# A change to a kernel

A Trainium2 kernel in Tile. Each change is traced through the code before it is run; then its result is given, and at the end why.

## The inputs

From the reference program:

~~~python
D_MODEL = 1024
BATCH = 1
SEQ = 512
DEPTH = 1
GRID_W = 64
CTX_LEN = 256
CONV_W = 1024
CONV_K = 3
N_HEADS = 16
HEAD_DIM = 64
ATTN_W = N_HEADS * HEAD_DIM
WIN_ROWS_MAX = 8
WIN_COLS = 16
ROPE_BASE = 10000.0
EPS = 1e-6
N_BRANCH = 2
IN_SIZES = [CONV_W] * 4 + [ATTN_W] * 4 + [D_MODEL] * N_BRANCH
IN_COLS = sum(IN_SIZES)
K_OFF = 4 * CONV_W + ATTN_W
V_END = 4 * CONV_W + 3 * ATTN_W
kernel_name = "hybrid_gated_conv_neighbourhood_attn_block"
_drawn_inputs = setup_inputs
def setup_inputs(seed: int = 0) -> dict:
    key = jax.random.key(seed)
    ks = jax.random.split(key, 16)
    f32 = jnp.float32
    nrm = lambda k, shape, s: jax.random.normal(k, shape, f32) * s
    return {
        "x": nrm(ks[0], (BATCH, SEQ, D_MODEL), 1.0),
        "c": nrm(ks[1], (BATCH, D_MODEL), 1.0),
        "ctx": nrm(ks[2], (BATCH, CTX_LEN, D_MODEL), 1.0),
        "c_ctx": nrm(ks[3], (D_MODEL,), 1.0),
        "w_mod": nrm(ks[4], (DEPTH, D_MODEL, 3 * D_MODEL), D_MODEL ** -0.5),
        "b_mod": nrm(ks[5], (DEPTH, 3 * D_MODEL), 0.02),
        "pre_g": 1.0 + nrm(ks[6], (DEPTH, D_MODEL), 0.05),
        "post_g": 1.0 + nrm(ks[7], (DEPTH, D_MODEL), 0.05),
        "w_in": nrm(ks[8], (DEPTH, D_MODEL, IN_COLS), D_MODEL ** -0.5),
        "conv_w": nrm(ks[9], (DEPTH, CONV_K, CONV_W), CONV_K ** -0.5),
        "conv_b": nrm(ks[10], (DEPTH, CONV_W), 0.02),
        "rpb": nrm(ks[11], (DEPTH, N_HEADS, 2 * WIN_ROWS_MAX - 1, 2 * WIN_COLS - 1), 0.1),
        "w_out_conv": nrm(ks[12], (DEPTH, CONV_W, D_MODEL), CONV_W ** -0.5),
        "w_out_attn": nrm(ks[13], (DEPTH, ATTN_W, D_MODEL), ATTN_W ** -0.5),
        "w_o": nrm(ks[14], (DEPTH, D_MODEL, D_MODEL), D_MODEL ** -0.5),
    }
def setup_inputs(seed=0):
    import zlib
    import numpy as np
    out = dict(_drawn_inputs(seed))
    spreads = {}
    factors = {'conv_b': 8.0, 'rpb': 8.0}
    for name, (base, spread) in spreads.items():
        noise = np.random.default_rng([zlib.crc32(name.encode()), seed]).standard_normal(out[name].shape)
        drawn = base * np.exp(spread * noise) if base else spread * noise
        out[name] = __import__('jax').numpy.asarray(drawn.astype(out[name].dtype))
    for name, factor in factors.items():
        out[name] = (out[name] * factor).astype(out[name].dtype)
    return out
~~~

## The kernel

This version passes the check below. Parts that the changes do not touch are left out, as marked.

~~~python
import math
from contextlib import ExitStack
import concourse.bass as bass
import concourse.tile as tile
from concourse import mybir
from concourse.masks import make_identity
from concourse._compat import with_exitstack
F32 = mybir.dt.float32
F32R = mybir.dt.float32r
AF = mybir.ActivationFunctionType
ALU = mybir.AluOpType
AX = mybir.AxisListType
P = 128
D = 1024
KT = 8
S = 512
C = 256
EPS = 1e-6
NPAIR = 8
PG, QG, BM, CW, CB = 0, 8, 16, 40, 64
@with_exitstack
def layer(ctx: ExitStack, tc, xp, ctxt, ctxT, cc, wmod, small, wfirst, win, wout, wo, rel, tab, out):
    nc = tc.nc
    const = ctx.enter_context(tc.tile_pool(name="const", bufs=1))
    hp = ctx.enter_context(tc.tile_pool(name="hp", bufs=1, reuse_waits="tile"))
    wp = ctx.enter_context(tc.tile_pool(name="wp", bufs=2))
    cv = ctx.enter_context(tc.tile_pool(name="cv", bufs=2))
    pp = ctx.enter_context(tc.tile_pool(name="pp", bufs=1, space=bass.MemoryType.PSUM))
    dr = ctx.enter_context(tc.tile_pool(name="dr", bufs=1, space=bass.MemoryType.DRAM))
    class Banks:
        def __init__(self, *tags):
            self.tags, self.n = tags, 0
        def __call__(self):
            self.n += 1
            return pp.tile([P, S], F32, name="ps", tag=f"bank{self.tags[self.n % len(self.tags)]}")
    sp = const.tile([P, 72], F32, name="sp")
    ident = const.tile([P, P], F32, name="ident")
    make_identity(nc, ident)
    eps = const.tile([P, 1], F32, name="eps")
    hcv = const.tile([P, 32], F32, name="hcv")
    cosin = const.tile([P, 2, S], F32, name="cosin")
    gains = const.tile([P, KT], F32, name="gains")
    th = [hp.tile([P, 2, S], F32R, name=f"h{k}") for k in range(KT)]
    hx = [t[:, 0] for t in th], [t[:, 1] for t in th]
    thc = [hp.tile([P, 2, 2, C], F32R, name=f"hc{i}") for i in range(4)]
    hcs = [thc[k // 2][:, k % 2] for k in range(KT)]
    hc = [t[:, 0] for t in hcs], [t[:, 1] for t in hcs]
    usc = [dr.tile([P, S], F32, name=f"usc{j}") for j in range(KT)]
    csc = dr.tile([1, D], F32, name="csc")
    asc = [dr.tile([P, 2, S], F32, name=f"asc{g}") for g in range(2)]
    def split(H, L, src, scale=None, pinned=False):
        if scale is None:
            cast = nc.scalar.copy(H, src)
            if pinned:
                tc.keep_in_program_order(cast)
            nc.vector.tensor_sub(L, src, H.bitcast(F32))
        else:
            nc.scalar.mul(H, src, scale)
            nc.vector.scalar_tensor_tensor(
                out=L, in0=src, scalar=scale, in1=H.bitcast(F32), op0=ALU.mult, op1=ALU.subtract
            )
    def wtile(shape):
        return wp.tile(shape, F32R, name="w", bufs=4)
    ring = wp.tile([P, 6, S], F32, name="ring", bufs=1)
    turn = [0]
    class Chunk:
        def __init__(self, src):
            self.raws = []
            for i in range(2):
                at = 2 * (turn[0] % 3)
                turn[0] += 1
                for o in range(2):
                    nc.sync.dma_start(ring[:, at + o], src[:, 2 * i + o])
                self.raws.append(ring[:, at:at + 2].rearrange("p u (k c) -> p u k c", k=4))
        def split(self, pinned=False):
            t = [wtile([P, 4, 2, 256]) for _ in range(2)]
            for x, raw in zip(t, self.raws):
                H, L = (x[:, :, y].rearrange("p k (u c) -> p k u c", u=2) for y in range(2))
                split(H, L, raw.rearrange("p u k c -> p k u c"), pinned=pinned)
            k = range(KT)
            return tuple([t[i // 4][:, i % 4, y] for i in k] for y in range(2)) + ([t[i // 4][:, i % 4] for i in k],)
        def first(self, keep=False):
            (b11, b12), (b21, b22) = self.b = [(r[:, 0], r[:, 1]) for r in self.raws]
            t, sums = (wtile([P, 2, 2, 4, P]) for _ in range(2))
            split(t[:, 0, 0], t[:, 0, 1], b11)
            nc.vector.tensor_add(b11, b11, b12)
            split(sums[:, 0, 0], sums[:, 0, 1], b11)
            split(t[:, 1, 0], t[:, 1, 1], b21)
            nc.vector.tensor_add(b11, b11, b22)
            split(sums[:, 1, 0], sums[:, 1, 1], b11)
            self.keep = keep
            if not keep:
# ... lines 93 to 96 left out
        def second(self):
            t, last = (wtile([P, 2, 2, 4, P]) for _ in range(2))
            (_, b12), (b21, b22) = self.b
            if self.keep:
                split(last[:, 1, 0], last[:, 1, 1], b12)
                nc.vector.tensor_add(b12, b12, b22)
            for n, x, b in (("T3", t[:, 0], b12), ("T4", t[:, 1], b21), ("B22", last[:, 0], b22)):
                split(x[:, 0], x[:, 1], b)
                self.B[n] = x
            self.B["B12"] = last[:, 1]
    behind = None
    class Chunks:
        def __init__(self, srcs):
            self.srcs, self.n, self.ahead, self.raw = srcs, 0, {}, {}
        def load(self, n):
            if n < len(self.srcs) and n not in self.ahead and n not in self.raw:
                self.raw[n] = Chunk(self.srcs[n][0])
                if behind is None:
                    self.ready(n)
                else:
                    behind[self.srcs[n][1] == "v"].append(lambda: self.ready(n))
        def ready(self, n):
            if n in self.raw:
                c, kind = self.raw.pop(n), self.srcs[n][1]
                self.ahead[n] = c.first(kind == "qk") if kind and kind != "v" else c.split(kind == "v")
        def __call__(self):
            self.load(self.n)
            self.ready(self.n)
            self.n += 1
            w = self.ahead[self.n - 1]
            if isinstance(w, Chunk):
                w.second()
            else:
                self.load(self.n)
            return w
        def more(self):
            self.load(self.n)
    def step_T(ps, w, u, m, k):
        (H, L, _), (mH, mL) = w, m
        cs = slice(u * P, (u + 1) * P)
        nc.tensor.matmul(ps, lhsT=H[k][:, cs], rhs=mH[k], start=k == 0, stop=False)
        nc.tensor.matmul(ps, lhsT=H[k][:, cs], rhs=mL[k], start=False, stop=False)
        nc.tensor.matmul(ps, lhsT=L[k][:, cs], rhs=mH[k], start=False, stop=k == KT - 1)
    def proj_T(ps, w, u, m):
        for k in range(KT):
            step_T(ps, w, u, m, k)
    def proj_N(ps, w, m, ts):
        (H, _, both), (mH, mL) = w, m
        for k in range(KT):
            nc.tensor.matmul(
                ps, lhsT=mH[k][:, ts], rhs=both[k].rearrange("p a c -> p (a c)"), start=k == 0, stop=False,
                skip_group_check=True,
            )
        for k in range(KT):
            nc.tensor.matmul(
                ps[:, :256], lhsT=mL[k][:, ts], rhs=H[k], start=False, stop=k == KT - 1, skip_group_check=True
            )
    def unit2(w):
        if isinstance(w, Chunk):
            b = w.B["B12"], w.B["B22"]
            return [[b[k // 4][:, y, k % 4] for k in range(KT)] for y in range(2)]
        return [[x[:, P:] for x in y] for y in w[:2]]
    def proj_c(ps, w):
        H, L = unit2(w)
        for k in range(KT):
            nc.tensor.matmul(
                ps, lhsT=H[k], rhs=hcs[k].rearrange("p a c -> p (a c)"), start=k == 0, stop=False,
                skip_group_check=True,
            )
        for k in range(KT):
            nc.tensor.matmul(
                ps[:, :C], lhsT=L[k], rhs=hc[0][k], start=False, stop=k == KT - 1, skip_group_check=True
            )
    def summed(ps):
        t = cv.tile([P, S], F32, name="ta")[:, :256]
        nc.scalar.copy(t, ps[:, 256:])
        nc.vector.tensor_add(t, t, ps[:, :256])
        return t
    def qk(p):
        return win[16 + 4 * (p // 2) + p % 2]
    def vz(g, i):
        return win[16 + 4 * g + 2 + i]
    plan = [
        [("qk", 1), ("cx", 4), ("bz", 4)],
        [("qk", 2), ("v", 1)],
        [("qk", 3), ("zb", 0), ("cx", 5)],
        [("qk", 4), ("v", 2), ("bz", 5)],
        [("qk", 5), ("zb", 1), ("cx", 6)],
        [("qk", 6), ("v", 3), ("bz", 6)],
        [("qk", 7), ("zb", 2), ("cx", 7)],
        [("bz", 7), ("g", 0), ("g", 1)],
    ]
    where = {
        "qk": qk, "v": lambda g: vz(g, 0), "zb": lambda g: vz(g, 1), "g": lambda j: win[32 + j],
        "cx": lambda j: win[2 * j], "bz": lambda j: win[2 * j + 1],
    }
    def paired(n, i):
        return n == "g" or n == "v" and i == 1 or n == "qk" and i in (1, 2, 3, 4, 6) or n == "zb" and i < 3 or n in ("cx", "bz") and i > 3
    order = [(win[i], False) for i in range(8)] + [(qk(0), False), (vz(0, 0), False)]
    order += [(where[n](i), n if paired(n, i) else False) for f in plan for n, i in f] + [(vz(3, 1), paired("zb", 3))]
    merge = ["g2", "g3", "y0", "g4", "y1", "g5", "y2", "g6", "y3", "g7", "y4", "y5", "y6", "y7"]
    order += [(win[32 + int(m[1])], paired("g", int(m[1]))) if m[0] == "g" else (wout[int(m[1])], False) for m in merge]
    chunk = Chunks(order)
    padded = const.tile([P, S + 16], F32, name="cs")
# ... lines 201 to 203 left out
    def margins():
        nc.scalar.copy(padded[:, 1:8], cs[:, 504:511])
        nc.scalar.copy(padded[:, S + 8:S + 15], cs[:, 1:8])
    def conv_in(psc, psx):
        nc.scalar.copy(cs, psc)
        nc.vector.tensor_mul(cs, cs, psx)
        margins()
    def conv_out(j, psb, psz):
        y = cv.tile([P, S], F32, name="ta")
        def cw(i):
            return hcv[:, 8 * i + j:8 * i + j + 1]
# ... lines 215 to 219 left out
        z = cv.tile([P, S], F32, name="tb")
# ... lines 221 to 225 left out
    def block(i, j):
        h = hx
        ks, ts = slice(4 * i, 4 * i + 4), slice(256 * j, 256 * j + 256)
        return [[x[:, ts] for x in y[ks]] for y in h]
    A11, A12, A22 = block(0, 0), block(1, 0), block(1, 1)
    blocks_h = {}
    def product(ps, act, w, start):
        for k in range(4):
            for x, y, o in ((0, 0, 0), (0, 1, 1), (1, 0, 2)):
                nc.tensor.matmul(
                    ps, lhsT=w[:, x, k], rhs=act[y][k], start=start and k + o == 0, stop=k == 3 and o == 2,
                    skip_group_check=True,
                )
    def pair(c1, c2, w=None):
        w = w or chunk().B
        a, b, e = (pj()[:, :256] for _ in range(3))
        first, second = slice(0, 256), slice(256, S)
        product(a, A11, w["B11"], True)
        nc.scalar.copy(c1[:, first], a)
        product(b, A12, w["B21"], True)
        product(e, blocks_h["X1"], w["T1"], True)
        nc.scalar.copy(c2[:, second], e)
        product(a, blocks_h["S2"], w["T2"], False)
# ... lines 249 to 251 left out
        yield
        product(b, A22, w["T4"], True)
        product(a, blocks_h["S3"], w["T3"], False)
        nc.scalar.copy(c1[:, second], a)
# ... lines 256 to 261 left out
    def both_units():
        return [cv.tile([P, S], F32, name="tc", bufs=3) for _ in range(2)]
    def conv_pairs(j):
        c, x = both_units()
        yield from pair(c, x)
        nc.vector.tensor_mul(cs, c, x)
        margins()
        yield
        b, z = both_units()
        yield from pair(b, z)
        conv_out(j, b, z)
        yield
    def conv(j):
        w = chunk()
        psc = unit(w, 0)
        yield
        conv_in(psc, unit(w, 1))
        yield
        w = chunk()
        psb = unit(w, 0)
        yield
        conv_out(j, psb, unit(w, 1))
        yield
    pj = Banks(0, 1, 2, 3, 4, 5)
    def unit(w, i, m=hx):
        ps = pj()
        proj_T(ps, w, i, m)
        return ps
    def block_sums():
# ... lines 291 to 293 left out
        for k in range(4):
            a, b = (cv.tile([P, S], F32, name="tc", bufs=3) for _ in range(2))
# ... lines 296 to 302 left out
            for x, names, tag in ((a, ("S2", "S3"), f"u{k}"), (b, ("S4", "X1"), ("a2", "a3", "s0", "s1")[k])):
                t = hp.tile([P, 2, S], F32R, name=f"{names[0]}{k}", tag=tag)
                split(t[:, 0], t[:, 1], x)
                for n, ts in zip(names, (h0, h1)):
                    for y in range(2):
                        blocks_h[n][y].append(t[:, y, ts])
            yield
    with ExitStack() as p0:
        st = p0.enter_context(tc.tile_pool(name="st", bufs=1, reuse_waits="tile"))
        cb = st.tile([P, 2, D], F32, name="cb")
        def load_x(src, i, n, tag, pool, bufs=1):
            xt = pool.tile([P, D], F32, name=n, tag=tag, bufs=bufs)
            nc.sync.dma_start(xt, src[i * P:(i + 1) * P])
            return xt
        tps = Banks(6, 7)
        slabs = {}
        def load_slab(k):
            for j in (8 + k, k):
                slabs[j] = st.tile([P, D], F32, name="wm", bufs=6)
                nc.sync.dma_start(slabs[j], wmod[j])
        cols = {}
        def condition(k, v, halves=(0, 1)):
            if 0 in halves:
                cols[k, v] = st.tile([P, 2], F32, name=f"col{v}", bufs=4)
            for i in halves:
                junk = st.tile([P, D], F32, name="junk")
                nc.vector.tensor_tensor_reduce(
                    out=junk, in0=slabs[(8 + k, k)[i]], in1=cb[:, v], scale=1.0,
                    scalar=bsc1[:, k:k + 1] if i == 0 else sp[:, BM + k:BM + k + 1],
                    op0=ALU.mult, op1=ALU.add, accum_out=cols[k, v][:, i:i + 1],
                )
        def modulate(k, v, m, H, L):
            col = cols.pop((k, v))
            nc.scalar.activation(m, m, AF.Identity, bias=col[:, 1:2], scale=col[:, 0:1])
            split(H, L, m)
        ones = st.tile([1, P], F32, name="ones")
        crow = hp.tile([1, 2, S], F32, name="crow", tag="a0")
        bsc1 = const.tile([P, KT], F32, name="bsc1")
        tops = const.tile([P, 4], F32, name="tops")
        topc = const.tile([P, 2], F32, name="topc")
        diag = st.tile([P, 2, P], F32, name="diag")
        allones = st.tile([P, P], F32, name="allones")
        acc = [pp.tile([P, S], F32, name="ps", tag=f"bank{i}") for i in range(6)]
        raws, first = {}, {}
        def load_first(k):
            raws[k] = st.tile([P, 768], F32, name="fraw", bufs=3)
            nc.sync.dma_start(raws[k], wfirst[k])
        def cast_first(k):
            H, L = (st.tile([P, 768], F32R, name=n, bufs=3) for n in ("fH", "fL"))
            first[k] = H, L
            nc.scalar.copy(H, raws[k])
        def rest_first(k):
            H, L = first[k]
            nc.vector.tensor_sub(L, raws[k], H.bitcast(F32))
        def turn_x(k):
            tp = tps()
            for t in range(4):
                nc.tensor.transpose(tp[:, t * P:(t + 1) * P], xn[t][:, k * P:(k + 1) * P], ident)
            return tp
        def steps(k):
            H, L = first.pop(k)
            for i in range(6):
                cs = slice(i * P, (i + 1) * P)
                nc.tensor.matmul(acc[i], lhsT=H[:, cs], rhs=hx[0][k], start=k == 0, stop=False)
            for i in range(6):
                cs = slice(i * P, (i + 1) * P)
                nc.tensor.matmul(acc[i], lhsT=L[:, cs], rhs=hx[0][k], start=False, stop=False)
            for i in range(6):
                cs = slice(i * P, (i + 1) * P)
                nc.tensor.matmul(acc[i], lhsT=H[:, cs], rhs=hx[1][k], start=False, stop=k == KT - 1)
        E = mybir.EngineType
        with tc.manual_schedule(engines={E.PE, E.DVE, E.Activation, E.SP}):
# ... lines 375 to 384 left out
            nc.scalar.activation(const.tile([P, 1], F32, name="dummy"), eps, AF.Sqrt)
            junk_a = hp.tile([P, D], F32, name="junka", tag="a1")
            def square(i):
                top = tops[:, i:i + 1]
                if i < 2:
                    junk = st.tile([P, D], F32, name="junk")
                    nc.vector.tensor_tensor_reduce(
                        out=junk, in0=xn[i], in1=xn[i], scale=1.0, scalar=0.0, op0=ALU.mult, op1=ALU.add, accum_out=top
                    )
                else:
                    nc.scalar.activation(junk_a, xn[i], AF.Square, accum_out=top)
            def root(i):
                top = tops[:, i:i + 1]
                nc.scalar.activation(top, top, AF.Sqrt, bias=eps, scale=1.0 / D)
            def norm(i):
                top = tops[:, i:i + 1]
                nc.vector.reciprocal(top, top)
                if i < 3:
                    nc.vector.tensor_scalar(out=xn[i], in0=xn[i], scalar1=top, scalar2=None, op0=ALU.mult)
                else:
                    nc.scalar.mul(xn[i], xn[i], top)
            def spread(i):
                ps = tps()
                nc.tensor.matmul(ps, lhsT=ones, rhs=crow[:, i], start=True, stop=True)
                return ps
            def kept(i, ps):
                nc.scalar.copy(cb[:, 0, i * S:(i + 1) * S], ps)
            def keep_busy(n):
                for _ in range(n):
                    nc.tensor.matmul(acc[5][:, :256], lhsT=ident, rhs=cb[:, 0, :256], start=True, stop=True)
            wide = [spread(i) for i in range(2)]
            square(0)
            square(1)
            kept(0, wide[0])
            root(0)
            norm(0)
            root(1)
            norm(1)
            kept(1, wide[1])
            square(2)
            root(2)
            nc.vector.tensor_scalar(out=bsc1, in0=sp[:, BM + 8:BM + 16], scalar1=1.0, scalar2=None, op0=ALU.add)
            norm(2)
            square(3)
            root(3)
            norm(3)
            condition(0, 0, [0])
            turned_x = {k: tps() for k in range(2)}
            for t in range(4):
                keep_busy(1 if t < 2 else 2)
                for k in range(2):
                    nc.tensor.transpose(turned_x[k][:, t * P:(t + 1) * P], xn[t][:, k * P:(k + 1) * P], ident)
            keep_busy(3)
            for k in range(KT):
# ... lines 439 to 443 left out
                if k == KT - 1:
                    nc.vector.tensor_scalar(out=hcv, in0=sp[:, CW:CW + 32], scalar1=0.5, scalar2=None, op0=ALU.mult)
                if k + 1 < KT:
                    condition(k + 1, 0, [0])
                m = st.tile([P, S], F32, name="m", bufs=2)
                tp = turned_x.pop(k)
                for x in (hx[0][k], m):
                    nc.scalar.activation(x, tp, AF.Identity, bias=col[:, 1:2], scale=col[:, 0:1])
                nc.vector.tensor_sub(hx[1][k], m, hx[0][k].bitcast(F32))
                if k + 3 < KT:
# ... lines 454 to 458 left out
                if k + 2 < KT:
                    turned_x[k + 2] = turn_x(k + 2)
            chunk.ahead[3] = after.split()
            nc.sync.dma_start(csc, cb[0:1, 0])
            nc.sync.dma_start(cb[:, 1], cc[1:2].broadcast_to([P, D]))
            nc.scalar.activation(cb[:, 1], cb[:, 1], AF.Silu)
            cn = [load_x(ctxt, i, f"c{i}", f"a{2 + i}", hp) for i in range(2)]
            ctT4 = [hp.tile([P, 4, C], F32, name=f"ctT{i}", tag="a0" if i == 0 else "u3") for i in range(2)]
# ... lines 467 to 472 left out
            for i in range(2):
                nc.vector.tensor_scalar(out=diag[:, i], in0=ident, scalar1=topc[:, i:i + 1], scalar2=None, op0=ALU.mult)
        chunk.n = 3
        ctT = [ctT4[k // 4][:, k % 4] for k in range(KT)]
# ... lines 477 to 482 left out
        pj.tags = (0, 1, 2, 3, 4, 5)
        norms = tps()[:, :C]
        nc.tensor.matmul(norms, lhsT=allones, rhs=diag.rearrange("p a c -> p (a c)"), start=True, stop=True)
        every = bass.AP(norms.tensor, norms.offset, [norms.ap[0], [0, 4], [1, C]])
        for t in ctT4:
            nc.vector.tensor_mul(t, t, every)
        nc.sync.dma_start(cosin, tab)
        def modulate_c(k):
            if k < 5:
                load_slab(k)
            condition(k, 1)
            nc.scalar.mul(cols[k, 1][:, 0:1], cols[k, 1][:, 0:1], sp[:, PG + k:PG + k + 1])
            modulate(k, 1, ctT[k], hc[0][k], hc[1][k])
        ks = [5, 6, 7, 4, 0, 1, 2, 3]
        work = [lambda k=k: modulate_c(k) for k in ks]
        sums = block_sums()
        for j in range(2, 4):
            for _ in conv(j):
                for f in work[:2]:
                    f()
                if not work:
                    next(sums)
                del work[:2]
    attn = {}
    pa = ExitStack()
    aw = pa.enter_context(tc.tile_pool(name="aw", bufs=2, reuse_waits="tile"))
    lo, hi = slice(0, 64), slice(64, P)
    psS, psT, psO = Banks(3, 4), Banks(5, 6), Banks(7)
    bt = aw.tile([P, 5, 256], F32, name="bt", bufs=1)
    nc.vector.memset(bt[:, 4], 0.0)
    V, KQ = {}, {}
    def rope(x, src):
        u = cv.tile([P, S], F32, name="tb")
        nc.vector.tensor_mul(u, src, cosin[:, 1])
        nc.vector.tensor_mul(x, src, cosin[:, 0])
        for i in range(2):
            nc.gpsimd.dma_start(x[i::2], u[1 - i::2], accum_op=ALU.add, max_dma_last_dim=2048)
        return x
    later = []
    def step(items):
        due, later[:] = later[:], []
        for f, units in due:
            if units == 0:
                f()
        next(items)
        for f, units in due:
            if units == 1:
                f()
            elif units > 1:
                later.append((f, units - 1))
    def values(g):
        w = chunk()
        for p in (2 * g, 2 * g + 1):
            V[p] = aw.tile([P, 6, 2, P], F32R, name="V", bufs=3)
        for t in range(6):
            ps = pj()
            n = t % 4
            proj_N(ps, w, hx if t < 4 else hc, slice(n * P, (n + 1) * P))
            vs = summed(ps)
            for i, p in enumerate((2 * g, 2 * g + 1)):
                src = vs[:, i * P:(i + 1) * P].rearrange("p (h d) -> p h d", h=2)
                split(V[p][:, t, :, 0:64], V[p][:, t, :, 64:P], src)
            if t % 2:
                yield
    def keys_queries(p):
        w = chunk()
        q, k = both_units()
        blocks = paired("qk", p)
        if blocks:
            for _ in pair(q, k, w.B):
                yield
            rope(q, q)
            yield
            rope(k, k)
        else:
            rope(q, unit(w, 0))
            yield
            rope(k, unit(w, 1))
            yield
        qd, qe = ([aw.tile([P, S], F32R, name=n, bufs=3) for h in range(2)] for n in ("qd", "qe"))
        ks = [aw.tile([P, S + C], F32R, name="ks", bufs=3) for h in range(2)]
        lows = aw.tile([P, S + C], F32R, name="kl", bufs=1)
        KQ[p] = qd, qe, ks
        def queries():
            for dst, src in ((slice(0, 448), slice(64, S)), (slice(448, S), slice(0, 64))):
                split(qd[0][:, dst], qe[0][:, dst], q[:, src], 0.125)
            for t in (qd, qe):
                for o in (lo, hi):
                    nc.gpsimd.dma_start(t[1][o], t[0][hi])
                nc.gpsimd.dma_start(t[0][hi], t[0][lo])
        def keys(src, cols, pinned=False):
            split(ks[0][:, cols], lows[:, cols], src, pinned=pinned)
        def rest():
            keys(k, slice(0, S), blocks)
            nc.gpsimd.dma_start(ks[1][lo], ks[0][hi])
            nc.gpsimd.dma_start(ks[1][hi], lows[hi])
            nc.gpsimd.dma_start(ks[0][hi], lows[lo])
        if blocks:
            later.append((queries, 0))
        else:
            queries()
        ps = pj()
        proj_c(ps, w)
        keys(summed(ps), slice(S, S + C))
        later.append((rest, 2 if blocks and len(plan[p - 1]) > 2 else 1))
        yield
    whole = []
    def scores(p, h, b):
        qd, qe, ks = KQ[p]
        if b == 0:
            nc.sync.dma_start(bt[:, 2 * h:2 * h + 2], rel[p, h])
        s = psS()
        qs = slice(b * P, (b + 1) * P)
        if b < 3:
            t = ks[h][:, b * P:(b + 2) * P]
            kt = bass.AP(t.tensor, t.offset, [t.ap[0], [(4 - b) * P, 2], [1, 2 * P]])
            for n, lhs in enumerate((qd[h], qe[h])):
                nc.tensor.matmul(
                    s.rearrange("p (a c) -> p a c", a=2), lhsT=lhs[:, qs], rhs=kt, start=n == 0, stop=n == 1
                )
        else:
            kt = ks[h].rearrange("p (t c) -> p t c", c=P)
            s4 = s.rearrange("p (t c) -> p t c", c=P)
            n = 0
            for lhs in (qd[h], qe[h]):
                for o, i in ((slice(0, 2), slice(0, 4, 3)), (slice(2, 4), slice(4, 6))):
                    nc.tensor.matmul(
                        s4[:, o], lhsT=lhs[:, qs], rhs=kt[:, i], start=n == 0, stop=n == 3, skip_group_check=True
                    )
                    n += 1
        e = 2 * h + (b == 3)
        m = aw.tile([P, 1], F32, name="m", bufs=4)
        s3 = s.rearrange("p (a c) -> p a c", a=2)
        nc.vector.tensor_tensor_reduce(
            out=s3, in0=s3, in1=bt[:, e::4 - e][:, 0:2], scale=-1.0, scalar=3.0e38,
            op0=ALU.add, op1=ALU.min, accum_out=m,
        )
        pt = aw.tile([P, S], F32, name="pt", bufs=3)
        if b % 2 == 0:
            z = aw.tile([P, 2], F32, name="z", bufs=4)
            nc.scalar.activation(pt, s, AF.Exp, bias=m, scale=-1.0, accum_out=z[:, 0:1])
            whole[:] = pt, z
        else:
            first, z = whole
            nc.scalar.activation(pt, s, AF.Exp, bias=m, scale=-1.0, accum_out=z[:, 1:2])
            nc.vector.reciprocal(z, z)
            for i, x in enumerate((first, pt)):
                nc.scalar.mul(x, x, z[:, i:i + 1])
        return pt
    def turn2(pts, b, TH, TL):
        tps = [psT().rearrange("p (c q) -> p c q", c=4) for _ in pts]
        for tp, pt in zip(tps, pts):
            for c in range(4):
                nc.tensor.transpose(tp[:, c], pt[:, c * P:(c + 1) * P], ident)
        for n, tp in enumerate(tps):
            split(TH[:, b + n], TL[:, b + n], tp)
    def gather(p, h, TH, TL):
        r, q = (lo, hi)[h], (hi, lo)[h]
        if h == 0 and p % 2 == 0:
            t = hp.tile([P, 2, S], F32, name=f"at{p}", tag=f"a{p // 2 % 2}")
            attn[p], attn[p + 1], attn[p, "both"] = t[:, 0], t[:, 1], t
        o = psO()
        o3 = o.rearrange("p (b q) -> p b q", b=4)
        work = [(4, slice(0, 4), lambda t: t[:, :, 2]), (5, slice(0, 4), lambda t: t[:, :, 3])]
        work.append((0, slice(0, 4, 3), lambda t: t[:, 0:4:3, 0]))
        for k in range(1, 3):
            work.append((k, slice(k - 1, k + 1), lambda t, k=k: t.rearrange("p b c q -> p (b c) q")[:, 4 * k - 3:4 * k + 1:3]))
        work.append((3, slice(2, 4), lambda t: t[:, 2:4, 1]))
        for n, (kt, dst, src) in enumerate(work):
            for t in (TH, TL):
                nc.tensor.matmul(
                    o3[:, dst], lhsT=V[p][:, kt, h], rhs=src(t),
                    start=n == 0 and t is TH, stop=n == len(work) - 1 and t is TL,
                )
        tmp = cv.tile([P, S], F32, name="ta")
        nc.scalar.copy(tmp[r], o[q])
        nc.vector.tensor_add(attn[p][r, 64:512], o[r, :448], tmp[r, :448])
        nc.vector.tensor_add(attn[p][r, 0:64], o[r, 448:], tmp[r, 448:])
    def gate(p, psz):
        z = cv.tile([P, S], F32, name="tb")
        nc.scalar.activation(z, psz, AF.Tanh, scale=0.5)
        nc.vector.scalar_tensor_tensor(out=z, in0=z, scalar=1.0, in1=psz, op0=ALU.add, op1=ALU.mult)
        nc.vector.scalar_tensor_tensor(
            out=attn[p], in0=attn[p], scalar=0.5, in1=z, op0=ALU.mult, op1=ALU.mult
        )
    def gate2(g):
        if paired("zb", g):
            z = both_units()
            yield from pair(*z)
            for i in range(2):
                gate(2 * g + i, z[i])
        else:
            w = chunk()
            gate(2 * g, unit(w, 0))
            yield
            gate(2 * g + 1, unit(w, 1))
        if g < 2:
            nc.sync.dma_start(asc[g], attn[2 * g, "both"])
        yield
    G = {}
    def merge_gates(j):
        G[j] = hp.tile([P, 2, S], F32, name=f"g{j}", tag=f"hc{j % 4}")
        if paired("g", j):
            yield from pair(G[j][:, 0], G[j][:, 1])
            nc.scalar.activation(G[j], G[j], AF.Tanh, scale=0.5)
            yield
        else:
            w = chunk()
            for i in range(2):
                nc.scalar.activation(G[j][:, i], unit(w, i), AF.Tanh, scale=0.5)
                yield
    def chain(*gs):
        for g in gs:
            yield from g
    def half_conv(j):
        for _ in range(2):
            next(convs[j])
            yield
    for g in (keys_queries(0), values(0)):
        for _ in g:
            next(sums, None)
    later.pop()[0]()
    convs = {j: conv_pairs(j) if paired("cx", j) else conv(j) for j in range(4, KT)}
    fill = []
    for p in range(NPAIR):
        f = []
        for name, i in plan[p]:
            f.append({
                "qk": (lambda i: (keys_queries(i), 3)), "v": (lambda i: (values(i), 3)),
                "cx": (lambda i: (half_conv(i), 2)), "bz": (lambda i: (half_conv(i), 2)),
                "zb": (lambda i: (gate2(i), 2)), "g": (lambda i: (merge_gates(i), 2)),
            }[name](i))
        fill.append(f)
    pj.tags = (0, 1, 2)
    blocks = [(p, h, b) for p in range(NPAIR) for h in range(2) for b in range(4)]
    pts = {n: scores(*blocks[n]) for n in range(2)}
    T = None
    behind = [], []
    done = 0
    for i, (p, h, b) in enumerate(blocks):
        slot = i % 8
        if slot == 0:
            items = chain(*(g for g, _ in fill[p]))
            total, done = sum(n for _, n in fill[p]), 0
        upto = -(-total * (slot + 1) // 8)
        while done < upto:
            step(items)
            done += 1
        if T is not None and b == 0:
            gather(*T)
        if i + 2 < len(blocks):
            pts[i + 2] = scores(*blocks[i + 2])
        if b == 0:
            TH = aw.tile([P, 4, 4, P], F32R, name="TH", bufs=1)
            TL = aw.tile([P, 4, 4, P], F32R, name="TL", bufs=1)
            T = p, h, TH, TL
        if b % 2:
            turn2([pts.pop(i - 1), pts.pop(i)], b - 1, TH, TL)
        for f in behind[0]:
            f()
        behind = [behind[1], []]
    behind = None
    last = gate2(3)
    next(last)
    gather(*T)
    for _ in last:
        pass
    pa.close()
    bp = ctx.enter_context(tc.tile_pool(name="bp", bufs=1, reuse_waits="tile"))
    pj = Banks(3, 4, 5, 6, 7, 0, 1, 2)
    reloaded = [bp.tile([P, S], F32, name=f"ur{k}", tag=f"as{k}") for k in range(KT)]
    early = [cv.tile([P, S], F32, name=("ta", "tb")[k % 2]) for k in range(4)]
# ... lines 755 to 758 left out
    def parts(n, srcs, ks):
        for k in ks:
            t = bp.tile([P, 2, S], F32R, name=f"{n}s{k}")
            split(t[:, 0], t[:, 1], srcs[k])
            yield t
    us, at = [], []
    for n, _ in enumerate(chain(merge_gates(2), merge_gates(3))):
        ks = range(4 * (n % 2), 4 * (n % 2) + 4)
        if n < 2:
            us += parts("u", reloaded, ks)
        elif n < 4:
            at += parts("a", early + [attn[k] for k in range(4, KT)], ks)
    ua = [([x[:, 0] for x in t], [x[:, 1] for x in t]) for t in (us, at)]
    raws = [hp.tile([P, 2, S], F32, name=f"m{i}", tag=f"a{i}") for i in range(2)] + [None, None]
    def operand(name, pool, tags):
        return [pool.tile([P, 2, 2, 256], F32R, name=f"{name}{i}", tag=t) for i, t in enumerate(tags)]
    def stationary(t):
        return lambda m, k, ts: t[k // 2][:, m, k % 2, ts]
    def quarter(name, pool, tags):
        return [pool.tile([P, 2, S], F32, name=f"{name}{q}", tag=t) for q, t in enumerate(tags)]
    def load_block(t, r, c):
        for q in range(2):
            k = 4 * r + 2 * q
            nc.sync.dma_start(t[q], wo[c, :, k:k + 2])
    def total(dst, x, y):
        for q in range(2):
            nc.vector.tensor_add(dst[q], x[q], y[q])
    def moving(src, dst=None):
        if dst is None:
            t = [wtile([P, 2, 2, S]) for _ in range(2)]
            dst = [[x[:, y] for x in t] for y in range(2)]
        for q in range(2):
            split(dst[0][q], dst[1][q], src[q])
        return dst
    h0, h1 = slice(0, 256), slice(256, S)
    def sums1(q):
        nc.vector.tensor_sub(raws[q][:, :, h1], raws[2 + q][:, :, h1], raws[q][:, :, h1])
        nc.vector.scalar_tensor_tensor(
            out=raws[q][:, :, h0], in0=raws[q][:, :, h1], scalar=-1.0, in1=raws[q][:, :, h0],
            op0=ALU.mult, op1=ALU.subtract,
        )
    cond = bp.tile([P, D], F32, name="cond", tag="gpost")
    nc.sync.dma_start(cond, csc.broadcast_to([P, D]))
    halves, fetched = [(k, slice(i * S, (i + 1) * S)) for k in range(KT) for i in range(2)], []
    def fetch_half():
        if len(fetched) < len(halves):
            k, cols = halves[len(fetched)]
            t = cv.tile([P, S], F32, name="wg", tag="tc", bufs=3)
            nc.sync.dma_start(t, wmod[16 + k][:, cols])
            fetched.append(t)
    turned = [0]
    def gain_half():
        n = turned[0]
        turned[0] += 1
        (k, cols), t = halves[n], fetched[n]
        tc.keep_in_program_order(nc.vector.tensor_tensor_reduce(
            out=t, in0=t, in1=cond[:, cols], scale=1.0,
            scalar=bsc1[:, k:k + 1] if n % 2 else sp[:, BM + 16 + k:BM + 17 + k],
            op0=ALU.mult, op1=ALU.add, accum_out=(gains if n % 2 else bsc1)[:, k:k + 1],
        ))
        fetch_half()
    for _ in range(3):
        fetch_half()
    for j in range(KT):
# ... lines 823 to 827 left out
        for i in range(2):
# ... lines 829 to 833 left out
            if j == 7 and i == 0:
                A2 = [bp.tile([P, 2, S], F32R, name=f"A2{k}", tag=f"us{k}") for k in range(4)]
                for k in range(3):
                    split(A2[k][:, 0], A2[k][:, 1], raws[2 + k // 2][:, k % 2])
        nc.vector.tensor_add(m2, g[0], g[1])
        if j < 4:
            for _ in merge_gates(j + 4):
                gain_half()
        if j == 4:
            nc.vector.tensor_mul(gains, gains, sp[:, QG:QG + KT])
            nc.vector.tensor_scalar(out=gains[:, 0:4], in0=gains[:, 0:4], scalar1=0.5, scalar2=None, op0=ALU.mult)
            nc.vector.tensor_scalar(out=gains[:, 4:8], in0=gains[:, 4:8], scalar1=-0.5, scalar2=None, op0=ALU.mult)
            gpost = bp.tile([P, D], F32, name="gpost", tag="gpost")
            for i in range(2):
                gb = cv.tile([P, S], F32, name="ta")
# ... lines 849 to 854 left out
        if j == 4:
            A11, S3 = operand("A11", hp, ("u2", "u3")), operand("S3", hp, ("a2", "a3"))
            for q in range(2):
                split(A11[q][:, 0], A11[q][:, 1], raws[q][:, :, h0])
                x = cv.tile([P, S], F32, name="tb").rearrange("p (k c) -> p k c", k=2)
# ... lines 860 to 867 left out
        if j == 6:
            nc.scalar.activation(const.tile([P, 1], F32, name="dummy2"), G[7][:, 1, :1], AF.Sqrt, bias=eps, scale=0.0)
# ... lines 870 to 875 left out
            total(T4, T2, B21)
    def tokens(ps, a, w, start, t, cols=slice(0, S), out=None):
        ts = slice(t * P, (t + 1) * P)
        out = ps[:, cols] if out is None else out
        for k in range(4):
            for x, y, o in ((0, 0, 0), (0, 1, 1), (1, 0, 2)):
                nc.tensor.matmul(
                    out, lhsT=a(x, k, ts), rhs=w[y][k // 2][:, k % 2, cols], start=start and k + o == 0,
                    stop=k == 3 and o == 2, skip_group_check=True,
                )
    def both(ps, a, w, start, then=lambda t: None):
        for t in range(2):
            tokens(ps[t], a, w, start, t)
            then(t)
    xr = [hp.tile([P, D], F32, name=f"xr{t}", tag=f"hc{(1, 3, 0, 2)[t]}") for t in range(4)]
    ys = [bp.tile([P, D], F32, name=f"ys{t}", tag=f"as{2 + t}") for t in range(4)]
    P1s, U2s = (bp.tile([P, 2, S], F32, name=n, tag=t) for n, t in (("P1s", "as6"), ("U2s", "as7")))
    sq = cs
    sums = const.tile([P, 4, 4], F32, name="sums")
    fa, fe, fb = ([pj() for _ in range(2)] for _ in range(3))
    def snap(dst, ps):
        return lambda t: nc.scalar.copy(dst[:, t], ps[t])
    def squares(t, cols, n, src, then=lambda: None):
        nc.scalar.activation(sq[:, :cols.stop - cols.start], src, AF.Square, accum_out=sums[:, t, n:n + 1])
        then()
        nc.vector.tensor_mul(ys[t][:, cols], src, gpost[:, cols])
    def added(a, b):
        y = cv.tile([P, S], F32, name="ta")[:, :a.shape[-1]]
        nc.vector.tensor_add(y, a, b)
        return y
    def partial(t, n, first):
        d = sums[:, t, 3:4]
        if first:
            nc.vector.tensor_scalar(out=d, in0=sums[:, t, n:n + 1], scalar1=0.25 / D, scalar2=EPS, op0=ALU.mult, op1=ALU.add)
        else:
            nc.vector.scalar_tensor_tensor(out=d, in0=sums[:, t, n:n + 1], scalar=0.25 / D, in1=d, op0=ALU.mult, op1=ALU.add)
    def close(t, n, parts):
        r = sums[:, t, n:n + 1]
        nc.scalar.activation(r, r, AF.Sqrt, bias=sums[:, t, 3:4], scale=0.25 / D)
        nc.vector.reciprocal(r, r)
        for i, (a, b) in enumerate(parts):
            nc.vector.scalar_tensor_tensor(
                out=ys[t][:, a:b], in0=ys[t][:, a:b], scalar=r, in1=xr[t][:, a:b],
                op0=ALU.mult, op1=ALU.add,
            )
            (nc.scalar if len(parts) == 3 and i == 1 else nc.sync).dma_start(out[t * P:(t + 1) * P, a:b], ys[t][:, a:b])
# ... lines 922 to 938 left out
    P5s = [cv.tile([P, S], F32, name="tb") for _ in range(2)]
# ... lines 940 to 946 left out
    t = [hp.tile([P, 2, S], F32R, name=f"wB22{i}", tag=f"h{2 + i}") for i in range(4)]
# ... lines 948 to 953 left out
    def block12(t):
        squares(t, c1, 1, added(U2s[:, t], fe[t]))
    both(fe, stationary(S4), wB22, False, block12)
    wT4 = moving(T4)
    U3s = bp.tile([P, 2, S], F32, name="U3s", tag="as6")
    def block22(t):
        snap(U3s, fa)(t)
        squares(2 + t, c1, 0, added(U3s[:, t], P5s[t]))
        partial(2 + t, 0, True)
        close(t, 1, ((0, 512), (512, 1024)))
# ... lines 964 to 977 left out
def kernel(**inputs):
# ... lines 979 to 982 left out
    ROWS, COLS, WC, H = 8, 64, 16, 16
    def units(w):
        return w.reshape(8, 128, -1, 128).transpose(2, 1, 0, 3)
    def chunks(u, order):
        u = u[np.array(order)]
        n = u.shape[0] // 2
        return np.ascontiguousarray(u.reshape(n, 2, 128, 8, 128).transpose(0, 2, 3, 1, 4)).reshape(n, 128, 8, 256)
# ... lines 990 to 1004 left out
    def by_block(w):
        w = w.reshape(-1, 128, 2, 4, 2, 128).transpose(0, 1, 2, 4, 3, 5)
        return np.ascontiguousarray(w).reshape(-1, 128, 4, 512)
# ... lines 1008 to 1010 left out
    def cols(z):
        return z.reshape(-1, 128).T
# ... lines 1013 to 1036 left out
    row, col = (t % 8).astype(np.float32), (t // 8).astype(np.float32)
# ... lines 1038 to 1040 left out
    sign = np.tile(np.repeat(np.array([1, -1], np.float32), 16), 4)[channels, None]
# ... lines 1042 to 1045 left out
    for n, z in arrays.items():
        feed[f"in_{n}"] = np.ascontiguousarray(z)
        args[n] = nc.dram_tensor(f"in_{n}", z.shape, mybir.dt.from_np(z.dtype), kind="ExternalInput").ap()
    args["out"] = nc.dram_tensor("out_x", (512, 1024), F32, kind="ExternalOutput").ap()
# ... lines 1050 to 1055 left out
~~~

## The check

Each version is built for the chip and then run in the instruction-level simulator with its race detector on. The run must end, and the outputs must be finite and agree with the reference within bounds. A version can fail by a data race, a semaphore race, a deadlock, NaN or inf, wrong values, a read of memory that it has not written, or a refusal by the build. The simulator fills memory that was never written with NaN and refuses most reads of bytes that still belong to an earlier tile. Tile gives a tile its slot at its first write; tiles of one tag take their slots in the order in which the code first writes them, while other ready work may be reordered; a deadlock over slots is found when the kernel is built. The race detector takes semaphore waits and drains, with what follows from them, as order. Queue order serves between TensorE's matmuls and transposes, except in the row-tile case below; on another engine it does not order a compute instruction's write after an earlier compute instruction's read, whatever the distance. It also counts as data races, when nothing orders them, two engines on one PSUM bank and 32-partition quadrant, reads included; two matmuls from different row tiles of one tiling mode into one bank and quadrant; and two Pool instructions in which different Q7 cores both read or both write the same 16 partitions, the cores being counted from each operand's start partition. A wait on an engine's compute instruction covers its earlier compute instructions. Most reads of SBUF or PSUM bytes last written under another tensor's name are refused, padding included.

## Change 1, to the kernel above

~~~diff
--- before.py
+++ after.py
@@ -34,8 +34,10 @@
             self.n += 1
             return pp.tile([P, S], F32, name="ps", tag=f"bank{self.tags[self.n % len(self.tags)]}")
     sp = const.tile([P, 72], F32, name="sp")
-    ident = const.tile([P, P], F32, name="ident")
+    wide = const.tile([P, 192], F32, name="ident")
+    ident, rolled = wide[:, :P], wide[:, 64:]
     make_identity(nc, ident)
+    nc.gpsimd.tensor_copy(wide[:, P:], wide[:, :64])
     eps = const.tile([P, 1], F32, name="eps")
     hcv = const.tile([P, 32], F32, name="hcv")
     cosin = const.tile([P, 2, S], F32, name="cosin")
@@ -167,8 +169,9 @@
             nc.tensor.matmul(
                 ps[:, :C], lhsT=L[k], rhs=hc[0][k], start=False, stop=k == KT - 1, skip_group_check=True
             )
-    def summed(ps):
-        t = cv.tile([P, S], F32, name="ta")[:, :256]
+    def summed(ps, t=None):
+        if t is None:
+            t = cv.tile([P, S], F32, name="ta")[:, :256]
         nc.scalar.copy(t, ps[:, 256:])
         nc.vector.tensor_add(t, t, ps[:, :256])
         return t
@@ -412,15 +415,15 @@
             def keep_busy(n):
                 for _ in range(n):
                     nc.tensor.matmul(acc[5][:, :256], lhsT=ident, rhs=cb[:, 0, :256], start=True, stop=True)
-            wide = [spread(i) for i in range(2)]
+            spreads = [spread(i) for i in range(2)]
             square(0)
             square(1)
-            kept(0, wide[0])
+            kept(0, spreads[0])
             root(0)
             norm(0)
             root(1)
             norm(1)
-            kept(1, wide[1])
+            kept(1, spreads[1])
             square(2)
             root(2)
             nc.vector.tensor_scalar(out=bsc1, in0=sp[:, BM + 8:BM + 16], scalar1=1.0, scalar2=None, op0=ALU.add)
@@ -538,11 +541,13 @@
             ps = pj()
             n = t % 4
             proj_N(ps, w, hx if t < 4 else hc, slice(n * P, (n + 1) * P))
-            vs = summed(ps)
-            for i, p in enumerate((2 * g, 2 * g + 1)):
-                src = vs[:, i * P:(i + 1) * P].rearrange("p (h d) -> p h d", h=2)
-                split(V[p][:, t, :, 0:64], V[p][:, t, :, 64:P], src)
+            if t % 2 == 0:
+                vs = cv.tile([P, 2, 256], F32, name="ta")
+            summed(ps, vs[:, t % 2])
             if t % 2:
+                for i, p in enumerate((2 * g, 2 * g + 1)):
+                    src = vs[:, :, i * P:(i + 1) * P].rearrange("p t (h d) -> p t h d", h=2)
+                    split(V[p][:, t - 1:t + 1, :, 0:64], V[p][:, t - 1:t + 1, :, 64:P], src)
                 yield
     def keys_queries(p):
         w = chunk()
@@ -587,6 +592,7 @@
         later.append((rest, 2 if blocks and len(plan[p - 1]) > 2 else 1))
         yield
     whole = []
+    places = [(0, 3, 1, 2), (3, 0, 1, 2), (3, 0, 1, 2)]
     def scores(p, h, b):
         qd, qe, ks = KQ[p]
         if b == 0:
@@ -631,33 +637,46 @@
         return pt
     def turn2(pts, b, TH, TL):
         tps = [psT().rearrange("p (c q) -> p c q", c=4) for _ in pts]
-        for tp, pt in zip(tps, pts):
-            for c in range(4):
-                nc.tensor.transpose(tp[:, c], pt[:, c * P:(c + 1) * P], ident)
+        for n, (tp, pt) in enumerate(zip(tps, pts)):
+            if b + n < 3:
+                for c in range(4):
+                    nc.tensor.transpose(tp[:, places[b + n][c]], pt[:, c * P:(c + 1) * P], ident)
+            else:
+                for r, c in ((hi, 0), (lo, 1)):
+                    nc.tensor.transpose(tp[:, 0, c * 64:(c + 1) * 64], pt[r, c * P:(c + 1) * P], ident[r, r])
+                for c in (2, 3):
+                    nc.tensor.transpose(tp[:, c - 1], pt[:, c * P:(c + 1) * P], rolled)
         for n, tp in enumerate(tps):
-            split(TH[:, b + n], TL[:, b + n], tp)
+            if b + n < 3:
+                ts = slice(64 + (b + n) * P, 64 + (b + n + 1) * P)
+                split(TH[:, :, ts], TL[:, :, ts], tp)
+            else:
+                H, L = (t.rearrange("p c (a q) -> p c a q", q=64)[:, 0:3, 0::7] for t in (TH, TL))
+                split(H, L, tp[:, 0:3].rearrange("p c (a q) -> p c a q", q=64))
     def gather(p, h, TH, TL):
         r, q = (lo, hi)[h], (hi, lo)[h]
         if h == 0 and p % 2 == 0:
             t = hp.tile([P, 2, S], F32, name=f"at{p}", tag=f"a{p // 2 % 2}")
             attn[p], attn[p + 1], attn[p, "both"] = t[:, 0], t[:, 1], t
         o = psO()
-        o3 = o.rearrange("p (b q) -> p b q", b=4)
-        work = [(4, slice(0, 4), lambda t: t[:, :, 2]), (5, slice(0, 4), lambda t: t[:, :, 3])]
-        work.append((0, slice(0, 4, 3), lambda t: t[:, 0:4:3, 0]))
-        for k in range(1, 3):
-            work.append((k, slice(k - 1, k + 1), lambda t, k=k: t.rearrange("p b c q -> p (b c) q")[:, 4 * k - 3:4 * k + 1:3]))
-        work.append((3, slice(2, 4), lambda t: t[:, 2:4, 1]))
-        for n, (kt, dst, src) in enumerate(work):
+        def across(t):
+            t = t[:, 0, 192:320]
+            return bass.AP(t.tensor, t.offset, [t.ap[0], [3 * S + P, 2], [1, P]])
+        work = [(4, 0, S, lambda t: t[:, 1]), (5, 0, S, lambda t: t[:, 2])]
+        work.append((0, 0, 192, lambda t: t[:, 0, 0:192]))
+        work.append((1, 64, 320, lambda t: t[:, 3, 64:320]))
+        work.append((2, 192, 448, across))
+        work.append((3, 320, S, lambda t: t[:, 0, 320:S]))
+        for n, (kt, a, b, src) in enumerate(work):
+            out = o[:, a:b]
             for t in (TH, TL):
                 nc.tensor.matmul(
-                    o3[:, dst], lhsT=V[p][:, kt, h], rhs=src(t),
-                    start=n == 0 and t is TH, stop=n == len(work) - 1 and t is TL,
+                    out.rearrange("p (b q) -> p b q", b=2) if kt == 2 else out, lhsT=V[p][:, kt, h], rhs=src(t),
+                    start=n == 0 and t is TH, stop=n == len(work) - 1 and t is TL, skip_group_check=True,
                 )
         tmp = cv.tile([P, S], F32, name="ta")
         nc.scalar.copy(tmp[r], o[q])
-        nc.vector.tensor_add(attn[p][r, 64:512], o[r, :448], tmp[r, :448])
-        nc.vector.tensor_add(attn[p][r, 0:64], o[r, 448:], tmp[r, 448:])
+        nc.vector.tensor_add(attn[p][r], o[r], tmp[r])
     def gate(p, psz):
         z = cv.tile([P, S], F32, name="tb")
         nc.scalar.activation(z, psz, AF.Tanh, scale=0.5)
@@ -733,8 +752,8 @@
         if i + 2 < len(blocks):
             pts[i + 2] = scores(*blocks[i + 2])
         if b == 0:
-            TH = aw.tile([P, 4, 4, P], F32R, name="TH", bufs=1)
-            TL = aw.tile([P, 4, 4, P], F32R, name="TL", bufs=1)
+            TH = aw.tile([P, 4, S], F32R, name="TH", bufs=1)
+            TL = aw.tile([P, 4, S], F32R, name="TL", bufs=1)
             T = p, h, TH, TL
         if b % 2:
             turn2([pts.pop(i - 1), pts.pop(i)], b - 1, TH, TL)
~~~

### Trace

1. Hunks in order.
- `ident` becomes `wide[:, :P]` of a [128,192] fp32 const tile; `rolled = wide[:, 64:]`; a new GpSimd copy fills columns 128:192 from 0:64.
- `summed` takes an optional destination.
- `wide` renamed `spreads` in the manual section.
- `values`: `vs` is [P,2,256] under tag "ta"; the split into `V` covers two token tiles at once.
- `places`: chunk-to-slot table.
- `turn2`: permuted slots for b<3; for b=3 two 64-partition transposes and two through `rolled`, all in one `psT` tile (banks 5, 6); new split targets.
- `gather`: new work list into `psO` (bank 7), one final add.
- `TH`, `TL` become [P,4,512], the same 8 KiB each.

2. `wide`. `make_identity(nc, ident)` writes columns 0:128 and the copy writes 128:192, both under the name "ident". `rolled[k, n] = wide[k, 64+n]` is 1 where n = (k+64) mod 128, a permutation. The copy is SBUF to SBUF, legal for GpSimd, and both operands start at partition 0, so each Q7 core reads and writes its own 16 partitions. Tile tracks the read after `make_identity`. Growth is 256 bytes per partition. `ident` and `rolled` are bound before any reuse of the name `wide`, and the rename touches all three uses.

3. `values`. t=0 allocates `vs` (2048 bytes, the size of the other "ta" tiles) and `summed(ps, vs[:, 0])` fills half; t=1 fills `vs[:, 1]`, then splits into `V[p][:, 0:2, :, 0:64]` and `[..., 64:P]`. t=4,5 write `V[p][:, 4:6]`. Could another "ta" tile take the slot while `vs` is half filled? The `yield` comes only after the odd trip's splits, so no other code is traced between the two halves. Shapes are [P,2,2,64] on both sides, three free dims. All six token tiles are written; three yields remain, as `(values(i), 3)` expects.

4. `turn2`, b<3. Rolled query column j is token j+64 (`(slice(0, 448), slice(64, S))`), so block b covers tokens 64+128b onward, matching `ts`: 64:192, 192:320, 320:448. Chunks are c0 = key tile b, c1 = key tile b+1, c2 and c3 = context tiles 4 and 5.
- b=0, `(0, 3, 1, 2)`: key 0 in slot 0, key 1 in slot 3.
- b=1, `(3, 0, 1, 2)`: key 1 in slot 3, key 2 in slot 0.
- b=2: key 2 in slot 3, key 3 in slot 0.
Context always lands in slots 1 and 2. All four slots of `tp` are written before the split, by full 128-row transposes.

5. `turn2`, b=3, layout. Rows lo are tokens 448:512, rows hi are tokens 0:64. `slice(0, 4, 3)` makes c0 key tile 0 and c1 key tile 3. `(hi, 0)` writes `tp[:, 0, 0:64]`, `(lo, 1)` writes `tp[:, 0, 64:128]`. `rolled` moves rows 64:128 to columns 0:64 for slots 1 and 2. The split target `[:, 0:3, 0::7]` picks a=0 (tokens 0:64) and a=7 (448:512), in that order, so the placement agrees. The dropped quarters (hi rows with key tile 3, lo rows with key tile 0) matter only if `rel` leaves them unmasked; `rel` is built in the left-out part of `kernel`, so this is not decided.

6. `gather` coverage. Slots 0, 1, 2 are written over 0:512; slot 3 over 64:448.
- kt 0 reads slot 0, 0:192: key 0 from b=3 and b=0.
- kt 1 reads slot 3, 64:320: key 1 from b=0 and b=1.
- kt 2, `across`: starts at slot 0, column 192 (key 2 for b=1); the step 3·512+128 = 1664 gives element 1856 = slot 3, column 320 (key 2 for b=2), ending at 1984, inside the 2048-element row.
- kt 3 reads slot 0, 320:512: key 3 from b=2 and b=3.
No read touches slot 3 at 0:64 or 448:512. The first matmul has `start` and writes all 512 columns, so later ones accumulate. The output is now in token order, which the single add uses. Widths 192, 256 and 512 are even and within a bank.

7. The pair of half transposes. Which bank? `psT` increments before choosing: the first call gives n=1, bank 6, the second n=2, bank 5. Each `turn2` makes two calls, so `tps[0]` is bank 6 and `tps[1]` bank 5. At loop trip i=3 (p=0, h=0, b=3) the call is `turn2(..., 2, TH, TL)`; n=1 gives b+n=3 and `tp` is bank 5.
- First: `transpose(tp[:, 0, 0:64], pt[hi, 0:128], ident[hi, hi])`, operands on partitions 64:128.
- Second: `transpose(tp[:, 0, 64:128], pt[lo, 128:256], ident[lo, lo])`, operands on partitions 0:64.
Are these different row tiles? The Trainium skill, "TensorE: Matmul & The Clock Gate", says a transpose is a matmul and that the row position follows the SBUF start partition of the operands: here row 64 and row 0, both contracting over 64 rows and both writing 128 partitions, so the tiling mode is the same. Both outputs are `tp[:, 0, ...]`, all 128 partitions, so all four quadrants of bank 5 are written by both.

8. Does anything order the two? They are adjacent in the loop `for r, c in ((hi, 0), (lo, 1))`, on TensorE, with disjoint columns (bytes 0:256 and 256:512), so no data dependency links them. Their waits are on `pt`, `ident` and the release of bank 5, all produced by other engines before the first of them; none waits on the first transpose's completion. Tile gives two TensorE instructions in one tile queue order only, and the check does not accept queue order across row tiles. The Trainium skill, "PSUM — Partial Sum Buffer", states that different row tiles may not access one bank at the same time, that software must synchronise them, and that disjoint addresses in a bank and quadrant still collide. Both writes share the single tile `tp`, so separate banks do not save them. This is a PSUM bank conflict between row tiles, repeated at trips i=3, 7, ..., 63, sixteen times.

9. Weighing. Steps 2 to 4 and 6 close on their indices. The operands of step 7 start at partitions 0 and 64, legal tile positions, so the printed lines show no ground for a refusal; a builder objection to a 64-row transpose or to `rolled` stays a lesser possibility. The masking question of step 5 could give wrong values only at the end. The conflict of step 8 depends on no schedule, since no wait exists between the two instructions, and it is met at trip i=3. The forecast is a data race on bank 5.

Verdict before the run: it fails with a data race (chance of passing: 10 in 100).

### Result

The version failed with a data race.

~~~text
PsumBankConflict: PSUM bank conflict (core 0): PE WRITE(ps_1651) and the earlier PE WRITE(ps_1651) both use PSUM bank 5, partitions 0-31, and nothing orders them: the earlier instruction is PE instruction #763 and engine PE is only synchronized with PE instructions through #720. PSUM collision: two Tensor Engine matmuls from different row tiles (stationary operands at SBUF partitions 64 and 0, tiling mode 64x128) write the same PSUM bank quadrant (partitions 0-127 and 0-127) without ordering. The PE array runs different row tiles of one tiling mode concurrently; on trn2 this is NRT error 1004 (PSUM_COLLISION) at 4 or more fp32 columns per matmul and silently wrong sums at 1-2 columns.
Prior Instruction I-1656 :  PE Matmult out=[dt.float32@ps_1651_set:[[512, 128], [1, 64]]] in=[dt.float32@ident_73_set+12352:[[192, 64], [1, 64]], dt.float32@pt_1499_set+32768:[[512, 64], [1, 128]]] start_tensor_calc=True stop_tensor_calc=True is_transpose=True tile_size=(64, 128) tile_position=(64, 0) 
Current Instruction I-1657 :  PE Matmult out=[dt.float32@ps_1651_set+64:[[512, 128], [1, 64]]] in=[dt.float32@ident_73_set:[[192, 64], [1, 64]], dt.float32@pt_1499_set+128:[[512, 64], [1, 128]]] start_tensor_calc=True stop_tensor_calc=True is_transpose=True tile_size=(64, 128) tile_position=(0, 0) 
~~~

## Trying a fix

Steps 7 and 8 found this fault: I-1656 and I-1657 are the `(hi, 0)` and `(lo, 1)` transposes, at tile positions (64, 0) and (0, 0), both into ps_1651 on bank 5. The repair must keep one bank and give every transpose all 128 rows.

~~~diff
--- before.py
+++ after.py
@@ -643,8 +643,7 @@
                     nc.tensor.transpose(tp[:, places[b + n][c]], pt[:, c * P:(c + 1) * P], ident)
             else:
-                for r, c in ((hi, 0), (lo, 1)):
-                    nc.tensor.transpose(tp[:, 0, c * 64:(c + 1) * 64], pt[r, c * P:(c + 1) * P], ident[r, r])
-                for c in (2, 3):
-                    nc.tensor.transpose(tp[:, c - 1], pt[:, c * P:(c + 1) * P], rolled)
+                flat = tp.rearrange("p c q -> p (c q)")
+                for c, (o, perm) in enumerate(((0, rolled), (64, ident), (P, rolled), (2 * P, rolled))):
+                    nc.tensor.transpose(flat[:, o:o + P], pt[:, c * P:(c + 1) * P], perm)
         for n, tp in enumerate(tps):
             if b + n < 3:
~~~

All four transposes span 128 rows, so queue order serves. Chunk 0 through `rolled` fills 0:128, chunk 1 through `ident` replaces 64:192, and chunk 2 replaces 128:256. That leaves hi rows of key tile 0 at 0:64 and lo rows of key tile 3 at 64:128. The risks are the overlapping writes, a transpose through the permutation `rolled`, and the masks in left-out lines; none looks likely to fail. Chance of passing: 82 in 100.

The patched version passed the check.

The run confirms that the patched version passes the check, outputs within bounds; it was not run on a chip. The patch cures the fault: every transpose in the b=3 branch now spans 128 rows, and the context and split layout stay. It gives up the half-size transposes: chunks 0 and 1 are turned whole, and the halves not wanted are overwritten at columns 64:128 and 128:192. No other printed transpose takes half the partitions. One bank and 128 rows were a choice of this repair and not a must: the rule also allows row tiles that write separate banks, or a second transpose that waits for the first to complete.

## Why change 1 failed

The rule comes from the message and from the Trainium skill, "PSUM — Partial Sum Buffer", which agree: different row tiles of one tiling mode must not write one bank and quadrant at once, even at disjoint columns. At 64 fp32 columns a chip would likely raise error 1004 when they overlap (not run). The original kernel's transposes into `tp` all spanned 128 rows, so queue order sufficed.

The trace in hindsight. Steps 7 and 8 decided it, and both hold.

The build accepted the 64-row transposes and `rolled`, which settles step 9's doubt about a refusal. Step 5 left the masking open because `rel` comes from left-out lines. The patched version still drops the same two quarters: `gather` reads neither hi rows with key tile 3 nor lo rows with key tile 0, and its outputs agree with the reference, so those terms do not break the bounds in the simulator. The slot layout of steps 4 and 6, `across` included, is unchanged in the patched version and ran to that comparison.

To carry over. When a change slices a transpose's or matmul's operands to part of the partitions, such as the halves `lo` and `hi`, check whether two row tiles of one tiling mode write the same PSUM bank and 32-partition quadrant with no wait between them. Disjoint columns and TensorE queue order do not separate them.
